# A change to a kernel

A Trainium2 kernel in raw Bass. Each change is traced through the code before it is run; then its result is given, and at the end why.

## The inputs

From the reference program:

~~~python
D_MODEL = 1024
BATCH = 1
SEQ = 256
DEPTH = 2
N_EVEN = (DEPTH + 1) // 2
N_ODD = DEPTH // 2
A_WIDTH = D_MODEL // 2
A_HEADS = 4
A_HEAD_DIM = A_WIDTH // A_HEADS
MLSTM_CHUNK = 128
CONV_WIDTH = 5
B_WIDTH = D_MODEL - A_WIDTH
B_GROUPS = 4
B_GROUP_DIM = B_WIDTH // B_GROUPS
SGU_CHUNK = 128
AB_IN = 4 * A_WIDTH + 4 * A_HEADS + 2 * B_WIDTH
C_HEADS = 16
C_NOPE = 64
C_ROPE = 32
C_V = 64
Q_LORA = 384
KV_LORA = 256
C_IN = Q_LORA + KV_LORA + C_ROPE
ROPE_BASE = 10000.0
Q_BLOCK = 128
D_FF = 4 * D_MODEL
EPS = 1e-6
DEPTH_2 = 1
N_HEADS = 16
HEAD_DIM = D_MODEL // N_HEADS
N_MIXERS = 2
CHUNK = 64
LEFT_CHUNKS = 8
BAND = (LEFT_CHUNKS + 1) * CHUNK
REL_CLIP = 128
N_REL = (CHUNK - 1) + REL_CLIP + 1
D_FF_2 = int(math.ceil(D_MODEL * 8 / 3 / 256) * 256)
N_A_LAYERS = (DEPTH_2 + N_MIXERS - 1) // N_MIXERS
RMS_EPS = 1e-6
_drawn_inputs = setup_inputs
def setup_inputs(seed=0):
    out = dict(first_inputs(seed))
    for name, value in second_inputs(seed + 1).items():
        if name != "x":
            out[name + "_2"] = value
    return out
def setup_inputs(seed=0):
    import zlib
    import numpy as np
    out = dict(_drawn_inputs(seed))
    spreads = {}
    factors = {'ab_norm': 2.903,
     'ab_head_g': 7.141,
     'ab_v_g': 7.022,
     'ab_bs': 7.614,
     'c_norm': 8.0,
     'c_q_g': 8.0,
     'c_kv_g': 8.0,
     'g_pre_mix_2': 3.263,
     'g_post_mix_2': 3.514,
     'g_pre_ffn_2': 3.67,
     'g_post_ffn_2': 4.847}
    for name, (base, spread) in spreads.items():
        noise = np.random.default_rng([zlib.crc32(name.encode()), seed]).standard_normal(out[name].shape)
        drawn = base * np.exp(spread * noise) if base else spread * noise
        out[name] = __import__('jax').numpy.asarray(drawn.astype(out[name].dtype))
    for name, factor in factors.items():
        out[name] = (out[name] * factor).astype(out[name].dtype)
    return out
~~~

## The kernel

This version passes the check below. Parts that the changes do not touch are left out, as marked.

~~~python
import math
from contextlib import ExitStack
import concourse.bass as bass
import numpy as np
from concourse import mybir
F32 = mybir.dt.float32
F32R = mybir.dt.float32r
I32 = mybir.dt.int32
ALU = mybir.AluOpType
ACT = mybir.ActivationFunctionType
AX = mybir.AxisListType
P = 128
D = 1024
KB = D // P
S = 256
TB = S // P
PIECE = 2048
RING = 3
EPS = 1e-6
NEG = -1.0e30
A_W, A_H, A_D, TAPS = 512, 4, 128, 5
PAD = (TAPS - 1) // 2
B_W, B_G = 512, 4
C_H, C_NOPE, C_ROPE, C_V = 16, 64, 32, 64
C_QK = C_NOPE + C_ROPE
HALF = C_ROPE // 2
Q_LORA, KV_LORA = 384, 256
C_IN = Q_LORA + KV_LORA + C_ROPE
CH = 256
D_FF = 4096
FC = D_FF // CH
H2, HD2, CHUNK = 16, 64, 64
REL_CLIP = 128
N_REL = CHUNK - 1 + REL_CLIP + 1
# ... lines 35 to 37 left out
P_QK, P_VA, P_VB, P_U, P_OA, P_AOUT = 0, 4, 6, 8, 10, 12
P_FFN0 = 16
P_CIN = P_FFN0 + 2 * FC
P_UQ = P_CIN + 3
P_UKV = P_UQ + 3
P_COUT = P_UKV + 2
P_FFN1 = P_COUT + 4
P_V2 = P_FFN1 + 2 * FC
P_QK2 = P_V2 + 4
# ... lines 47 to 50 left out
T_AB, T_AMIX, T_FFN0, T_C, T_LAT, T_CMIX, T_FFN1, T_2, T_2MIX, T_GLU = range(10)
T_BANKS = [4, 4, 4, 4, 3, 4, 4, 4, 4, 4]
T_BLOCKS = [8, 8, 8, 8, 5, 8, 8, 8, 8, 8]
VEC = {"ab_norm": 0, "ab_head_g": 8, "ab_bs": 12, "c_norm": 16, "c_q_g": 24, "c_kv_g": 27,
       "ffn_norm": 29, "g_pre_mix_2": 45, "g_pre_ffn_2": 53, "final_norm": 61, "ab_conv": 69}
# ... lines 56 to 67 stand in the diff
X_AT = {"ffn0": 0, "c": 4, "ffn1": 8, "fin": 12, "pre": 16, "glu": 20, "out": 24}
XN_AT = {T_AMIX: 0, T_LAT: 2, T_CMIX: 4, T_2MIX: 8}
PAIRS = {t: (2, 3, 0, 1) if t == T_AMIX else tuple(range(T_BANKS[t])) for t in range(len(T_BANKS))}
# ... lines 71 to 76 left out
def build(nc, d, out):
    ctx = ExitStack()
    with ctx:
        def sb(name, shape, dt=F32):
            return ctx.enter_context(nc.sbuf_tensor(name, shape, dt))
        def sem(name):
            return ctx.enter_context(nc.semaphore(name))
        psum = ctx.enter_context(nc.psum_tensor("psum", [P, 8, 512], F32))
        raw = sb("raw", [P, RING, PIECE])
        w_hi = sb("w_hi", [P, RING, PIECE], F32R)
        w_lo = sb("w_lo", [P, RING, PIECE], F32R)
# ... lines 88 to 94 left out
        g_hi = sb("g_hi", [P, 3, 2 * S], F32R)
        g_lo = sb("g_lo", [P, 3, 2 * S], F32R)
        ident = sb("ident", [P, P])
        mask = sb("mask", [P, 2, P])
        vecs = sb("vecs", [VECS, P])
# ... lines 100 to 105 stand in the diff
        gain2 = sb("gain2", [P, KB])
        r_both = sb("r_both", [P, TB])
        n_stat = sum(v[1] for v in JOBS.values())
        ssq = sb("ssq", [P, n_stat])
        msq = sb("msq", [P, n_stat])
        rstd = sb("rstd", [P, n_stat])
        pos_i = sb("pos_i", [P, TB], I32)
# ... lines 113 to 118 left out
        rel_t = sb("rel_t", [H2, N_REL])
# ... lines 120 to 143 left out
        vb = ca(TB, B_W)
# ... lines 145 to 148 left out
        ws_raw = g_act[:, 2, :].rearrange("p (g t) -> p g t", g=B_G)
        wsT = ca(B_G, P)
        vg_row = ca(B_W)
        gw_raw = ca(KB, 16)
        gb_row = ca(16)
# ... lines 154 to 173 left out
        v_tok = cc(TB, D)
# ... lines 175 to 182 left out
        rp = [xn[:, :, i * S:(i + 1) * S].rearrange("p t (h e) -> p t h e", h=C_H) for i in range(4)]
# ... lines 184 to 195 left out
        fin_row = c2(D)
        pm_row = c2(D)
        pf_row = c2(D)
# ... lines 199 to 210 stand in the diff
        rows2_loaded = sem("rows2_loaded")
        bias_loaded = sem("bias_loaded")
# ... lines 213 to 222 left out
        ss_act = sem("ss_act")
        ss_dve = sem("ss_dve")
        rstd_ready = sem("rstd_ready")
        x_ready = sem("x_ready")
        xn_ready = sem("xn_ready")
# ... lines 228 to 251 left out
        evac_vb = sem("evac_vb")
# ... lines 253 to 258 left out
        unit_done = sem("unit_done")
# ... lines 260 to 264 left out
        trig_ready = sem("trig_ready")
# ... lines 266 to 272 left out
        kfT_rope = sem("kfT_rope")
        krr_zero = sem("krr_zero")
# ... lines 275 to 280 stand in the diff
        qf_ready = sem("qf_ready")
        at_s, at_max, at_exp, at_pt, at_ptsb, at_pv = [
# ... lines 283 to 286 left out
        w_in = d["ab_w_in"][0].rearrange("(k p) n -> p k n", p=P)
# ... lines 288 to 296 left out
        for first, c0 in ((P_VA, 1024), (P_OA, 1536), (P_U, w_uv0), (P_VB, w_uv0 + B_W)):
            for j in range(2):
                SRC[first + j] = cols_of(ab_w, 4 * j, 4 * j + 4, c0, c0 + 512)
        for first, w in ((P_AOUT, d["ab_w_out"][0]), (P_COUT, d["c_w_out"][0]), (P_O2, d["w_o_2"][0])):
# ... lines 301 to 303 left out
        for j, (k0, k1) in enumerate(((0, 3), (3, 6), (6, 8))):
# ... lines 305 to 309 left out
        for j in range(8):
            c0 = (j % 2) * D + (j // 2) * CH
# ... lines 312 to 333 left out
        def bank(b, n=1):
            return psum[:, b:b + n, :].rearrange("p b c -> p (b c)")
# ... lines 336 to 338 left out
        def gain(t, k):
# ... lines 340 to 352 left out
                return gain2[:, k:k + 1]
# ... lines 354 to 359 stand in the diff
            def load(n, slot, src, wide=PIECE, a=None):
                if not (isinstance(n, int) and n < RING):
                    sp.wait_ge(lo_ready, n - RING + 1)
                dst = raw[:, slot, 0:wide].rearrange("p (a b) -> p a b", a=a)
                sp.dma_start(dst, src).then_inc(arrived[slot], 16)
            def load_static(n):
                load(n, n % RING, SRC[n], width(n), SRC[n].shape[1])
# ... lines 367 to 389 left out
                load(n, n % RING, wd[:, 2 * GC - 2:2 * GC, :], a=2)
# ... lines 391 to 397 stand in the diff
                load_static(n)
            ffn(P_FFN1, d["ffn_w1"][1], d["ffn_w2"][1])
            for n in range(P_V2, P_GLU):
                load_static(n)
            glu(P_GLU)
            out_v = out[0].rearrange("(t p) c -> p t c", p=P)
            for tb in range(TB):
                for half in range(2):
                    cs = slice(half * 512, (half + 1) * 512)
                    sp.wait_ge(x_ready, X_AT["out"] + 2 * tb + half + 1)
                    sp.dma_start(out_v[:, tb, cs], x[:, tb, cs]).then_inc(x_stored, 16)
            sp.wait_ge(x_stored, 16 * 2 * TB)
        @block.gpsimd
        def _(pool):
            steps = [0]
            def step(ins):
                steps[0] += 1
                ins.then_inc(pool_step, 1)
                pool.wait_ge(pool_step, steps[0])
# ... lines 417 to 422 left out
            def rms(name):
                c0, n, w = JOBS[name]
                if name in SS_ACT:
                    pool.wait_ge(ss_act, SS_ACT.index(name) + 1)
                else:
                    pool.wait_ge(ss_dve, SS_DVE.index(name) + 1)
# ... lines 429 to 439 left out
            for i in range(HALF):
                ins = pool.memset(freq[:, i:i + 1], float(np.float32(10000.0) ** np.float32(-i / HALF)))
            ins.then_inc(consts_ready, 1)
            rms("vb")
# ... lines 444 to 450 stand in the diff
                             krT[C_NOPE:C_QK, :].unsqueeze(1).to_broadcast([C_ROPE, C_H, S])).then_inc(kfT_rope, 1)
            for name in ("ffn10", "ffn11", "fin0", "fin1", "pre0", "pre1"):
                if name == "ffn10":
# ... lines 454 to 457 left out
                    pool.dma_start(fin_row, d["final_norm"].partition_broadcast(P)).then_inc(rows2_loaded, 16)
                    pool.dma_start(pm_row, d["g_post_mix_2"][0].partition_broadcast(P)).then_inc(rows2_loaded, 16)
                    pool.dma_start(pf_row, d["g_post_ffn_2"][0].partition_broadcast(P)).then_inc(rows2_loaded, 16)
# ... lines 461 to 466 left out
        def _(act):
            steps = [0]
            def step(ins):
                steps[0] += 1
                ins.then_inc(act_step, 1)
                act.wait_ge(act_step, steps[0])
            def hi(n):
                if n >= PIECES:
                    return
                act.wait_ge(arrived[n % RING], 16 * (n // RING + 1))
                if n >= RING:
                    act.wait_ge(piece_used, n - RING + 1)
                for dst, src in zip(views(n, w_hi, False), views(n, raw, True)):
                    ins = act.activation(dst, src, ACT.Copy)
                ins.then_inc(hi_ready, 1)
            def hi_loop(n0, i):
# ... lines 483 to 485 left out
                act.activation(w_hi[:, slot, :], raw[:, slot, :], ACT.Copy).then_inc(hi_ready, 1)
            def turn(t, *part_of):
                part_of = part_of or (None,)
                for at, q in list(enumerate(PAIRS[t]))[slice(*part_of)]:
                    act.wait_ge(turned, t_base(t) + at + 1)
                    for k in range(2 * q, min(2 * q + 2, T_BLOCKS[t])):
                        g = gain(t, k)
                        ins = act.activation(h_hi[:, k, :], bank(4 + q)[:, (k % 2) * S:(k % 2 + 1) * S], ACT.Copy,
                                             scale=1.0 if g is None else g)
                    ins.then_inc(h_hi_ready, 1)
            sums = [0]
            def squares(src, c, scale=1.0):
                if sums[0]:
                    act.wait_ge(ss_act, sums[0])
                sums[0] += 1
                act.activation(junk[:, 0:src.shape[-1]], src, ACT.Square, scale=scale,
                               accum_out=ssq[:, c:c + 1]).then_inc(ss_act, 1)
            def squares_x(jobs, x_at):
                for tb in range(TB):
                    act.wait_ge(x_ready, x_at + 2 * tb + 2)
                    squares(x[:, tb, :], JOBS[jobs[tb]][0])
            def row_out(n, b):
                act.wait_ge(row_spread, n + 1)
                act.activation(r_row[:, :], bank(b)[:, 0:S], ACT.Copy).then_inc(row_ready, 1)
# ... lines 510 to 543 stand in the diff
                squares(x[:, tb, :], JOBS["ab0"][0] + tb)
            hi(1)
            hi(2)
            act.wait_ge(vecs_turned, 2)
            act.activation(wsT[:, :, :], bank(1).rearrange("p (g t) -> p g t", g=B_G), ACT.Copy)
            act.activation(cols[:, KB:], bank(3)[:, KB:VECS], ACT.Copy).then_inc(cols_ready, 1)
# ... lines 550 to 560 left out
            act.wait_ge(rstd_ready, JOB_AT["ab1"] + 1)
            hi(P_VA + RING)
            silu(0)
            act.wait_ge(piece_used, P_VA + 2)
            for tb in range(TB):
                act.activation(v_ext[:, tb, :, 0:A_D], bank(4 + tb).rearrange("p (h e) -> p h e", h=A_H), ACT.Copy,
                               scale=rs(f"ab{tb}"))\
# ... lines 568 to 571 left out
            act.activation(a_col[:, :, :], tc[:, 0], ACT.Copy).then_inc(gcols_ready, 1)
            act.activation(e_col[:, :, :], tc[:, 1], ACT.Exp, scale=-1.0).then_inc(gcols_ready, 1)
            act.wait_ge(gcols_ready, 2)
# ... lines 575 to 586 stand in the diff
                if u >= 2:
# ... lines 588 to 590 left out
                at = back * A_H + h
# ... lines 592 to 599 left out
            act.wait_ge(piece_used, P_U + 2)
# ... lines 601 to 608 left out
            act.wait_ge(piece_used, P_OA + 2)
# ... lines 610 to 650 left out
            act.wait_ge(rstd_ready, JOB_AT["c1"] + 1)
            for j in range(2):
                hi(P_CIN + j + RING)
            for tb in range(TB):
                if tb == 0:
                    act.wait_ge(cin_half, 1)
# ... lines 657 to 663 stand in the diff
                act.wait_ge(piece_used, P_UQ + j + 1)
                for tb in range(TB):
                    ins = act.activation(q_tok[:, tb, j * 512:(j + 1) * 512], bank(2 * j + tb), ACT.Copy,
                                         scale=float(C_QK) ** -0.5)
                ins.then_inc(evac_q, 1)
                if j == 0:
                    act.wait_ge(krr_turned, 1)
                    act.activation(krT[C_NOPE:C_QK, :], psum[C_NOPE:C_QK, 7, 0:S], ACT.Copy).then_inc(krT_ready, 1)
                hi(P_UQ + j + RING)
            for j in range(2):
                act.wait_ge(piece_used, P_UKV + j + 1)
# ... lines 675 to 686 stand in the diff
                    act.wait_ge(at_pt[0], h - 1)
                for qb in range(2):
                    ins = act.activation(prob[:, h % 2, qb * S:(qb + 1) * S], bank(4 + h % 2)[:, qb * S:(qb + 1) * S],
# ... lines 690 to 704 stand in the diff
                for tb in range(TB):
                    act.activation(v2[:, tb, n * 512:(n + 1) * 512], bank(2 * n + tb), ACT.Copy,
                                   scale=r_both[:, tb:tb + 1]).then_inc(evac_v2, 1)
                hi(P_V2 + 2 * n + 1 + RING)
                if n == 0:
                    hi(P_V2 + 2 + RING)
            def copy_pt(h):
# ... lines 712 to 714 left out
                act.activation(probT2[:, h % 2, :], bank(4 + h % 2)[:, 0:3 * P], ACT.Copy).then_inc(at_ptsb[1], 1)
# ... lines 716 to 723 left out
            for j in range(8):
                if j >= 2:
                    exp2(2 * j - 4)
                    if j > 2:
# ... lines 728 to 740 stand in the diff
                    if tb == 0:
                        act.wait_ge(acc_half, stage + 1)
                    else:
                        act.wait_ge(piece_used, last + 1)
                    squares(bank(2 * tb, 2), JOBS[jobs[tb]][0], pre[tb])
# ... lines 746 to 754 left out
            def glu_hi(c, r):
                act.wait_ge(mul_out, hb + c + 1)
                act.activation(g_hi[:, r, :], g_mul[:, r, :], ACT.Copy).then_inc(g_hi_ready, 1)
# ... lines 758 to 780 left out
        def _(dve):
            steps = [0]
            def step(ins):
                steps[0] += 1
                ins.then_inc(dve_step, 1)
                dve.wait_ge(dve_step, steps[0])
            def lo(n):
                if n >= PIECES:
                    return
                dve.wait_ge(hi_ready, n + 1)
                for dst, src, high in zip(views(n, w_lo, False), views(n, raw, True), views(n, w_hi, False)):
                    ins = dve.tensor_tensor(dst, src, high, ALU.subtract)
                ins.then_inc(lo_ready, 1)
# ... lines 794 to 798 left out
            def turn(t, *part_of):
                part_of = part_of or (None,)
                for at, q in list(enumerate(PAIRS[t]))[slice(*part_of)]:
                    dve.wait_ge(h_hi_ready, t_base(t) + at + 1)
                    for k in range(2 * q, min(2 * q + 2, T_BLOCKS[t])):
                        g = gain(t, k)
                        ins = dve.scalar_tensor_tensor(
                            out=h_lo[:, k, :], in0=bank(4 + q)[:, (k % 2) * S:(k % 2 + 1) * S],
                            scalar=1.0 if g is None else g, in1=h_hi[:, k, :], op0=ALU.mult, op1=ALU.subtract)
                    ins.then_inc(h_lo_ready, 1)
            def rs(name, i=0):
                c = JOBS[name][0] + i
                return rstd[:, c:c + 1]
            def rs_wait(name):
                dve.wait_ge(rstd_ready, JOB_AT[name] + 1)
            def acc_wait(stage, last, tb):
                if tb == 0:
                    dve.wait_ge(acc_half, stage + 1)
                else:
                    dve.wait_ge(piece_used, last + 1)
            def residual(stage, last, jobs=None):
                for tb in range(TB):
                    if jobs:
                        rs_wait(jobs[tb])
                    acc_wait(stage, last, tb)
# ... lines 824 to 833 left out
            step(dve.memset(v_ext[:, :, :, A_D:A_D + 1], 1.0))
# ... lines 835 to 848 stand in the diff
                                               scalar=rs(f"ab{tb}"), in1=gb_row.rearrange("p (a b) -> p a b", a=2),
                                               op0=ALU.mult, op1=ALU.add)
            step(ins)
# ... lines 852 to 858 stand in the diff
            step(dve.tensor_scalar(nsel[0:A_H, :, :],
                                   ident[0:A_H, 0:A_H].unsqueeze(2).to_broadcast([A_H, A_H, P]), -1.0, None, ALU.mult))
            dve.wait_ge(gate_ln, 1)
            dve.scalar_tensor_tensor(out=fg, in0=fg, scalar=0.0, in1=g_ln[:, :, :], op0=ALU.min, op1=ALU.subtract)\
                .then_inc(gates_ready, 1)
            dve.wait_ge(row_ready, 1)
            def qk_out(j):
                dve.wait_ge(piece_used, P_QK + j + 1)
# ... lines 867 to 871 left out
            def conv(j):
                b0 = 2 * QK_ORDER[j]
                for t in range(TAPS):
                    for b in (b0, b0 + 1):
                        dst, src, w = qk_conv[:, b, :], qk_pad[:, b, t:t + S], col("ab_conv", 8 * t + b)
                        if t == 0:
                            ins = dve.tensor_scalar(dst, src, w, None, ALU.mult)
                        else:
                            ins = dve.scalar_tensor_tensor(out=dst, in0=src, scalar=w, in1=dst,
                                                           op0=ALU.mult, op1=ALU.add)
                        if t < TAPS - 1:
                            steps[0] += 1
                            ins.then_inc(dve_step, 1)
                            dve.wait_ge(dve_step, steps[0] - (b == b0))
                        elif b == b0:
                            step(ins)
                ins.then_inc(conv_done, 1)
# ... lines 889 to 897 left out
            step(dve.tensor_tensor_scan(cumf[0:A_H, 1, ::-1], one, rows[:, 1, 1, ::-1], 0.0, ALU.mult, ALU.add))
            step(dve.tensor_tensor(a_row[0:A_H, :, :], rows[:, :, 0, :], cumf[0:A_H, :, :], ALU.subtract))
            step(dve.tensor_tensor_scan(m_row[0:A_H, 0, :], a_row[0:A_H, 0, :], a_row[0:A_H, 0, :], 0.0,
                                        ALU.max, ALU.max))
            step(dve.tensor_tensor_scan(m_row[0:A_H, 1, ::-1], a_row[0:A_H, 1, ::-1], a_row[0:A_H, 1, ::-1], 0.0,
# ... lines 903 to 911 stand in the diff
            lo(7)
            lo(8)
            conv(3)
            lo(9)
            lo(10)
            dve.wait_ge(evac_vb, 2)
# ... lines 918 to 920 left out
            c0 = JOBS["vb"][0]
            dve.tensor_reduce(ssq[:, c0:c0 + 8], sq_g, AX.X, ALU.add).then_inc(ss_dve, 1)
# ... lines 923 to 933 left out
            def unit_out(u):
# ... lines 935 to 951 left out
                ins.then_inc(unit_done, 1)
                dve.wait_ge(unit_done, u + 1)
            dve.wait_ge(gcols_ready, 2)
            for u in range(2 * A_H):
                weigh(u)
                if u == 1:
# ... lines 958 to 963 stand in the diff
                                      ALU.mult).then_inc(vbn_ready, 1)
# ... lines 965 to 982 left out
            c1 = JOBS["ha"][0]
            dve.tensor_reduce(ssq[:, c1:c1 + 8], sq_g, AX.X, ALU.add).then_inc(ss_dve, 1)
            turn(T_AMIX, 0, 2)
            rs_wait("ha")
# ... lines 987 to 1044 left out
            ffn(P_FFN0, 0, T_FFN0, ("ffn00", "ffn01"), 1)
            dve.memset(krr[:, :, 0:C_NOPE], 0.0).then_inc(krr_zero, 1)
# ... lines 1047 to 1098 stand in the diff
                                bank((6, 7, 0, 1)[n % 4])[0:C_QK, :].rearrange("p (h t) -> p h t", h=2))\
                    .then_inc(evac_k2, 1)
# ... lines 1101 to 1109 left out
            def mixed(g, banks, hd, sums, inv, exped, pv):
# ... lines 1111 to 1114 left out
                for qb in range(TB):
                    dve.tensor_tensor(xn[:, qb, g * 512:(g + 1) * 512].rearrange("p (h e) -> p h e", h=8),
                                      bank(banks[qb]).rearrange("p (h e) -> p h e", h=8),
                                      inv[:, qb, hs].unsqueeze(2).to_broadcast([P, 8, hd]), ALU.mult)\
                        .then_inc(xn_ready, 1)
            for h in range(C_H + 1):
# ... lines 1121 to 1123 left out
                    pt_out(h - 1)
                if h == 10:
# ... lines 1126 to 1136 stand in the diff
                for half in range(2):
                    cs = slice(half * 512, (half + 1) * 512)
                    dve.scalar_tensor_tensor(out=x[:, tb, cs], in0=x[:, tb, cs], scalar=rs(f"fin{tb}"),
                                             in1=fin_row[:, cs], op0=ALU.mult, op1=ALU.mult).then_inc(x_ready, 1)
            rs_wait("pre1")
            c0, c1 = JOBS["fin0"][0], JOBS["pre0"][0]
            dve.tensor_tensor(r_both[:, :], rstd[:, c0:c0 + TB], rstd[:, c1:c1 + TB], ALU.mult)\
# ... lines 1144 to 1150 stand in the diff
            def bias_max(h):
                dve.wait_ge(at_s[1], h + 1)
# ... lines 1153 to 1159 left out
            for j in range(8):
                if j >= 2:
                    bias_max(2 * j - 4)
                dve.wait_ge(piece_used, P_QK2 + j + 1)
                dst = (kT2 if j % 2 else qT2)[:, 2 * (j // 2):2 * (j // 2) + 2, :]
                dve.scalar_tensor_tensor(out=dst, in0=bank(6 + j % 2).rearrange("p (b t) -> p b t", b=2),
                                         scalar=1.0 if j % 2 else float(HD2) ** -0.5,
                                         in1=r_row[:, :].unsqueeze(1).to_broadcast([P, 2, S]),
# ... lines 1168 to 1181 stand in the diff
                    dve.wait_ge(ss_act, SS_ACT.index(jobs[tb]) + 1)
                    step(dve.scalar_tensor_tensor(out=xn[:, tb, :], in0=bank(2 * tb, 2), scalar=pre[tb],
                                                  in1=row, op0=ALU.mult, op1=ALU.mult))
                for tb in range(TB):
                    rs_wait(jobs[tb])
                    for half in range(2):
                        cs = slice(half * 512, (half + 1) * 512)
                        dve.scalar_tensor_tensor(out=x[:, tb, cs], in0=xn[:, tb, cs], scalar=rs(jobs[tb]),
                                                 in1=x[:, tb, cs], op0=ALU.mult, op1=ALU.add).then_inc(x_ready, 1)
# ... lines 1191 to 1193 left out
            rs_wait("glu1")
            diagonal([rs("glu0"), rs("glu1")])
            hb, first = 2 * FC, P_GLU
            def glu_scale(c, r, n_gate):
                dve.wait_ge(piece_used, n_gate + 1)
# ... lines 1199 to 1201 left out
            def glu_mul(c, r, n_up):
                dve.wait_ge(act_out, hb + c + 1)
                dve.wait_ge(piece_used, n_up + 1)
# ... lines 1205 to 1235 left out
        def _(pe):
# ... lines 1237 to 1240 left out
            def h_block(k, tb=None):
                if tb is None:
                    return h_hi[:, k, :], h_lo[:, k, :]
                return h_hi[:, k, tb * P:(tb + 1) * P], h_lo[:, k, tb * P:(tb + 1) * P]
            def split(n):
                pe.wait_ge(lo_ready, n + 1)
            def turn(t, x_at=None, parts=None):
                n = T_BLOCKS[t]
                if x_at is not None:
                    parts = [(tb, 4 * g, 4 * g + 4, 2 * tb + g + 1) for tb in range(TB) for g in range(2)]
                elif parts is None:
                    parts = [(tb, 0, n, tb + 1) for tb in range(TB)]
                for tb, k0, k1, count in parts:
                    if t == T_AB:
                        pe.wait_ge(x_loaded[tb], 16)
                    elif x_at is not None:
                        pe.wait_ge(x_ready, x_at + count)
                    elif count is None:
                        pe.wait_ge(sgu_read, 2)
                    else:
                        pe.wait_ge(xn_ready, XN_AT[t] + count)
                    for k in range(k0, k1):
                        at = (k % 2) * S + tb * P
                        ins = pe.transpose(bank(4 + k // 2)[:, at:at + P],
                                           (x if x_at is not None else xn)[:, tb, k * P:(k + 1) * P], ident[:, :])
                        if tb == TB - 1 and (k % 2 or k == n - 1):
                            ins.then_inc(turned, 1)
# ... lines 1268 to 1270 left out
            def stationary_slice(slot, t, b, i, first_use=False):
                wh = w_hi[:, slot, :].rearrange("p (k c) -> p k c", k=KB)
                wl = w_lo[:, slot, :].rearrange("p (k c) -> p k c", k=KB)
                f = i // 2
                for k in range((i % 2) * KB // 2, (i % 2 + 1) * KB // 2):
                    if first_use and f == 0 and k % 2 == 0:
                        h_wait(t, k)
                    ins = product(bank(b)[:, f * S:(f + 1) * S],
                                  (wh[:, k, f * P:(f + 1) * P], wl[:, k, f * P:(f + 1) * P]),
                                  h_block(k), k == 0, k == KB - 1)
                if i == 3:
                    ins.then_inc(piece_used, 1)
            def stationary(slot, t, b, first_use=False):
                for i in range(4):
                    stationary_slice(slot, t, b, i, first_use)
            def moving_slice(first, j, banks, i, t=None):
# ... lines 1287 to 1295 left out
                if i == 3:
                    ins.then_inc(piece_used, 1)
            def moving(first, banks, t=None):
# ... lines 1299 to 1305 stand in the diff
                    for k in range(2):
                        for h in range(2):
                            ins = product(bank(2 * tb + h), act_of(k, tb),
                                          (wh[:, k, h * 512:(h + 1) * 512], wl[:, k, h * 512:(h + 1) * 512]),
# ... lines 1310 to 1322 stand in the diff
                    ins = pe.matmul(bank(b)[:, tb * P:(tb + 1) * P], ones[:, :], diag[:, tb, :], start=True, stop=True)
                ins.then_inc(row_spread, 1)
            pe.wait_ge(ident_ready, 1)
            pe.wait_ge(norm_loaded, 16)
# ... lines 1327 to 1334 stand in the diff
                    ins = product(bank(7)[:, 16 * tb:16 * tb + 16], h_block(k, tb), (gw_hi[:, k, :], gw_lo[:, k, :]),
                                  k == 0, k == KB - 1)
            ins.then_inc(gates_done, 1)
            spread_row(0, 6)
            pe.wait_ge(ws_loaded, 16)
            for g in range(B_G):
                pe.transpose(bank(1)[:, g * P:(g + 1) * P], ws_raw[:, g, :], ident[:, :])
            pe.wait_ge(vecs_loaded, 16 * (len(VEC) - 1))
            pe.transpose(bank(3)[:, 0:VECS], vecs[:, :], ident[0:VECS, 0:VECS]).then_inc(vecs_turned, 1)
# ... lines 1344 to 1369 left out
            def spread_m(u):
# ... lines 1371 to 1377 left out
                whole, half = (((0, 256), (384, 512)), ((256, 512), (0, 128)))[back]
# ... lines 1379 to 1437 left out
            for j in range(2):
                for i in range(4):
# ... lines 1440 to 1442 left out
                    if 2 * j + i // 2 < 3 and i % 2:
# ... lines 1444 to 1452 stand in the diff
                split(first)
                stationary(first % RING, t, 4, True)
# ... lines 1455 to 1511 left out
            for j in range(2):
# ... lines 1513 to 1521 left out
                if j == 1:
                    pe.wait_ge(evac_q, 3)
# ... lines 1524 to 1527 left out
                ins.then_inc(piece_used, 1)
            pe.wait_ge(q_roped, 2)
            pe.wait_ge(evac_k2, 1)
            pe.wait_ge(evac_vc, 1)
            for n in range(8):
# ... lines 1533 to 1542 left out
                                           q_tok[:, tb, h * C_QK:(h + 1) * C_QK], ident[:, :])
# ... lines 1544 to 1550 stand in the diff
                    pe.wait_ge(at_exp[0], h - 1)
# ... lines 1552 to 1690 left out
~~~

## The check

Each version is built for the chip and then run in the instruction-level simulator with its race detector on. The run must end, and the outputs must be finite and agree with the reference within bounds. A version can fail by a data race, a semaphore race, a deadlock, NaN or inf, wrong values, a read of memory that it has not written, or a refusal by the build. The simulator fills memory that was never written with NaN and refuses most reads of bytes that still belong to an earlier tile.

## Change 1, to the kernel above

~~~diff
--- before.py
+++ after.py
@@ -56,12 +56,13 @@
 VECS = 69 + TAPS * KB
 JOBS = {}
 for _name, _n, _w in [("ab0", 1, D), ("ab1", 1, D), ("vb", 8, 128), ("ha", 8, 128), ("ffn00", 1, D), ("ffn01", 1, D),
-                      ("c0", 1, D), ("c1", 1, D), ("cq", 2, Q_LORA), ("ckv", 2, KV_LORA), ("ffn10", 1, D),
+                      ("c0", 1, D), ("c1", 1, D), ("cq0", 1, Q_LORA), ("ckv0", 1, KV_LORA),
+                      ("cq1", 1, Q_LORA), ("ckv1", 1, KV_LORA), ("ffn10", 1, D),
                       ("ffn11", 1, D), ("fin0", 1, D), ("fin1", 1, D), ("pre0", 1, D), ("pre1", 1, D),
                       ("pm0", 1, D), ("pm1", 1, D), ("glu0", 1, D), ("glu1", 1, D), ("pf0", 1, D), ("pf1", 1, D)]:
     JOBS[_name] = (sum(v[1] for v in JOBS.values()), _n, _w)
 JOB_AT = {name: i for i, name in enumerate(JOBS)}
-SS_ACT = ["ab0", "ab1", "ffn00", "ffn01", "c0", "c1", "cq0", "ckv0", "cq", "ckv", "ffn10", "ffn11", "fin0", "fin1",
+SS_ACT = ["ab0", "ab1", "ffn00", "ffn01", "c0", "c1", "cq0", "ckv0", "cq1", "ckv1", "ffn10", "ffn11", "fin0", "fin1",
           "pre0", "pre1", "pm0", "pm1", "glu0", "glu1", "pf0", "pf1"]
 SQUARED = ("ffn00", "ffn01", "ffn10", "ffn11")
 SS_DVE = ["vb", "ha"]
@@ -100,6 +101,7 @@
         cols = sb("cols", [P, VECS])
         mhalf = sb("mhalf", [P, 8])
         mone = sb("mone", [P, 1])
+        exp_warm = sb("exp_warm", [P, 1])
         ones = sb("ones", [P, P])
         diag = sb("diag", [P, TB, P])
         r_row = sb("r_row", [P, S])
@@ -199,12 +201,16 @@
         arrived = [sem(f"arrived{i}") for i in range(RING)]
         hi_ready = sem("hi_ready")
         lo_ready = sem("lo_ready")
+        hi_half = sem("hi_half")
+        lo_half = sem("lo_half")
         piece_used = sem("piece_used")
         x_loaded = [sem(f"x_loaded{tb}") for tb in range(TB)]
         norm_loaded = sem("norm_loaded")
         vecs_loaded = sem("vecs_loaded")
         ws_loaded = sem("ws_loaded")
+        gw_loaded = sem("gw_loaded")
         ab_small = sem("ab_small")
+        vg_loaded = sem("vg_loaded")
         pos_loaded = sem("pos_loaded")
         rel_loaded = sem("rel_loaded")
         rel_stored = sem("rel_stored")
@@ -275,6 +281,7 @@
         evac_k = sem("evac_k")
         evac_k2 = sem("evac_k2")
         evac_vc = sem("evac_vc")
+        evac_vc1 = sem("evac_vc1")
         evac_q = sem("evac_q")
         q_roped = sem("q_roped")
         qf_turned = sem("qf_turned")
@@ -354,6 +361,17 @@
             if t == T_GLU:
                 return col("g_pre_ffn_2", k)
             return None
+        def load_vec(engine, name):
+            r0, v = VEC[name], d[name]
+            if name == "ab_conv":
+                v = v[0].rearrange("w (k p) -> (w k) p", p=P)
+            elif name == "ab_bs":
+                v = v[0]
+            elif name == "final_norm":
+                v = v.rearrange("(k p) -> k p", p=P)
+            else:
+                v = v.rearrange("l (k p) -> (l k) p", p=P)
+            return engine.dma_start(vecs[r0:r0 + v.shape[0], :], v)
         block = ctx.enter_context(nc.Block())
         @block.sync
         def _(sp):
@@ -391,7 +409,20 @@
             x_v = d["x"][0].rearrange("(t p) c -> p t c", p=P)
             for tb in range(TB):
                 sp.dma_start(x[:, tb, :], x_v[:, tb, :]).then_inc(x_loaded[tb], 16)
-            for n in range(P_FFN0):
+            for n in range(RING):
+                load_static(n)
+            sp.dma_start(gb_row, d["ab_gate_b"][0].partition_broadcast(P)).then_inc(ab_small, 16)
+            sp.dma_start(ws_raw[:, :, :], d["ab_ws"][0].rearrange("g t s -> t g s")).then_inc(ws_loaded, 16)
+            for name in VEC:
+                if name != "ab_norm":
+                    load_vec(sp, name).then_inc(vecs_loaded, 16)
+            for n in range(RING, RING + 3):
+                load_static(n)
+            sp.dma_start(vg_row, d["ab_v_g"][0].partition_broadcast(P)).then_inc(vg_loaded, 16)
+            sp.dma_start(pos_i[:, :], d["positions"][0].rearrange("(t p) -> p t", p=P),
+                         allow_slow_non_contiguous=True).then_inc(pos_loaded, 16)
+            sp.dma_start(rel_t[:, :], d["rel_bias_2"][0]).then_inc(rel_loaded, 16)
+            for n in range(RING + 3, P_FFN0):
                 load_static(n)
             ffn(P_FFN0, d["ffn_w1"][0], d["ffn_w2"][0])
             for n in range(P_CIN, P_FFN1):
@@ -444,7 +475,7 @@
             rms("ha")
             pool.wait_ge(rel_built, 1)
             pool.dma_start(rel_dram.ap(), rel_ext[:, :].unsqueeze(1).to_broadcast([H2, P, EXT])).then_inc(rel_stored, 16)
-            for name in ("ffn00", "ffn01", "c0", "c1", "cq", "ckv"):
+            for name in ("ffn00", "ffn01", "c0", "c1", "cq0", "ckv0", "cq1", "ckv1"):
                 rms(name)
             pool.wait_ge(krT_ready, 1)
             pool.tensor_copy(kfT[C_NOPE:C_QK, 0:C_H, :],
@@ -510,34 +541,17 @@
             def rs(name, i=0):
                 c = JOBS[name][0] + i
                 return rstd[:, c:c + 1]
-            def load_vec(name):
-                r0, v = VEC[name], d[name]
-                if name == "ab_conv":
-                    v = v[0].rearrange("w (k p) -> (w k) p", p=P)
-                elif name == "ab_bs":
-                    v = v[0]
-                elif name == "final_norm":
-                    v = v.rearrange("(k p) -> k p", p=P)
-                else:
-                    v = v.rearrange("l (k p) -> (l k) p", p=P)
-                return act.dma_start(vecs[r0:r0 + v.shape[0], :], v)
-            load_vec("ab_norm").then_inc(norm_loaded, 16)
-            act.dma_start(gw_raw[:, :, :], w_in[:, :, 4 * A_W:4 * A_W + 16]).then_inc(ab_small, 16)
-            for name in list(VEC)[::-1]:
-                if name != "ab_norm":
-                    load_vec(name).then_inc(vecs_loaded, 16)
-            act.dma_start(ws_raw[:, :, :], d["ab_ws"][0].rearrange("g t s -> t g s")).then_inc(ws_loaded, 16)
-            act.dma_start(gb_row, d["ab_gate_b"][0].partition_broadcast(P)).then_inc(ab_small, 16)
-            act.dma_start(vg_row, d["ab_v_g"][0].partition_broadcast(P)).then_inc(ab_small, 16)
-            act.dma_start(pos_i[:, :], d["positions"][0].rearrange("(t p) -> p t", p=P),
-                          allow_slow_non_contiguous=True).then_inc(pos_loaded, 16)
-            act.dma_start(rel_t[:, :], d["rel_bias_2"][0]).then_inc(rel_loaded, 16)
+            load_vec(act, "ab_norm").then_inc(norm_loaded, 16)
+            act.dma_start(gw_raw[:, :, :], w_in[:, :, 4 * A_W:4 * A_W + 16]).then_inc(gw_loaded, 16)
             act.wait_ge(vecs_turned, 1)
             act.activation(cols[:, 0:KB], bank(0)[:, 0:KB], ACT.Copy).then_inc(cols_ready, 1)
             act.wait_ge(cols_ready, 1)
             turn(T_AB)
-            hi(0)
-            act.wait_ge(ab_small, 48)
+            act.wait_ge(arrived[0], 16)
+            for c in range(2):
+                cs = slice(c * PIECE // 2, (c + 1) * PIECE // 2)
+                act.activation(w_hi[:, 0, cs], raw[:, 0, cs], ACT.Copy).then_inc((hi_half, hi_ready)[c], 1)
+            act.wait_ge(gw_loaded, 16)
             act.activation(gw_hi[:, :, :], gw_raw[:, :, :], ACT.Copy).then_inc(gw_hi_ready, 1)
             for tb in range(TB):
                 act.wait_ge(x_loaded[tb], 16)
@@ -575,12 +589,12 @@
             silu(1)
             hi(P_VB + RING)
             act.wait_ge(piece_used, P_VB + 2)
+            for tb in range(TB):
+                act.activation(vb[:, tb, :], bank(tb), ACT.Gelu_apprx_tanh, scale=rs(f"ab{tb}"))\
+                    .then_inc(evac_vb, 1)
             hi(P_VB + 1 + RING)
             silu(2)
             silu(3)
-            for tb in range(TB):
-                act.activation(vb[:, tb, :], bank(tb), ACT.Gelu_apprx_tanh, scale=rs(f"ab{tb}"))\
-                    .then_inc(evac_vb, 1)
             def decay_of(u):
                 h, back = u // 2, u % 2
                 act.wait_ge(spread, u + 1)
@@ -657,7 +671,7 @@
                 else:
                     act.wait_ge(piece_used, P_CIN + 3)
                 for name, c0, w in (("cq", 0, Q_LORA), ("ckv", Q_LORA, KV_LORA)):
-                    squares(bank(2 * tb, 2)[:, c0:c0 + w], JOBS[name][0] + tb, rs(f"c{tb}"))
+                    squares(bank(2 * tb, 2)[:, c0:c0 + w], JOBS[f"{name}{tb}"][0], rs(f"c{tb}"))
             turn(T_LAT)
             hi(P_CIN + 2 + RING)
             for j in range(3):
@@ -675,12 +689,16 @@
                 act.activation(kfT[0:C_NOPE, 8 * j:8 * j + 8:2, :],
                                bank((6, 2)[j], 2)[0:C_NOPE, :].rearrange("p (h t) -> p h t", h=4), ACT.Copy)\
                     .then_inc(evac_k, 1)
-                hi(P_UKV + j + RING)
+            act.wait_ge(evac_q, 3)
+            for half in range(TB):
+                ins = act.activation(v_tok[:, half, 512:], bank(4 + half), ACT.Copy)
+            ins.then_inc(evac_vc1, 1)
             for n in range(1, 8, 2):
                 act.wait_ge(qf_turned, n + 1)
                 act.activation(qfT[0:C_QK, 2 * n:2 * n + 2, :],
                                bank((6, 7, 0, 1)[n % 4])[0:C_QK, :].rearrange("p (h t) -> p h t", h=2), ACT.Copy)\
                     .then_inc(qf_ready, 1)
+            act.activation(exp_warm[:, :], mone[:, :], ACT.Exp)
             for h in range(C_H):
                 act.wait_ge(at_max[0], h + 1)
                 if h >= 2:
@@ -690,15 +708,15 @@
                                          ACT.Exp, bias=nmax[:, qb, h:h + 1], accum_out=psm[:, qb, h:h + 1])
                 ins.then_inc(at_exp[0], 1)
             turn(T_CMIX)
-            for j in range(3):
+            for j in range(-2, 3):
                 hi(P_COUT + j + RING)
             ffn(P_FFN1, FC, T_FFN1, ("ffn10", "ffn11"), X_AT["ffn1"])
             turn(T_2)
             hi(P_V2 + RING - 1)
             squares_x(("fin0", "fin1"), X_AT["fin"])
+            hi(P_V2 + RING)
             squares_x(("pre0", "pre1"), X_AT["pre"])
             row_out(1, 5)
-            hi(P_V2 + RING)
             for n in range(2):
                 act.wait_ge(piece_used, P_V2 + 2 * n + 2)
                 act.wait_ge(r_both_ready, 1)
@@ -728,13 +746,14 @@
                         copy_pt(2 * j - 5)
                     exp2(2 * j - 3)
                     copy_pt(2 * j - 4)
-                hi(P_QK2 + j + RING)
+                if j < 7:
+                    hi(P_QK2 + j + RING)
             for h in range(12, H2):
                 exp2(h)
                 copy_pt(h - 1)
             copy_pt(H2 - 1)
             turn(T_2MIX)
-            for j in range(3):
+            for j in range(-1, 3):
                 hi(P_O2 + j + RING)
             def squares_acc(stage, last, jobs, pre):
                 for tb in range(TB):
@@ -835,14 +854,20 @@
             step(dve.memset(ones_row[0:A_H, :], 1.0))
             dve.wait_ge(cols_ready, 1)
             turn(T_AB)
-            lo(0)
+            for c in range(2):
+                cs = slice(c * PIECE // 2, (c + 1) * PIECE // 2)
+                dve.wait_ge((hi_half, hi_ready)[c], 1)
+                dve.tensor_tensor(w_lo[:, 0, cs], raw[:, 0, cs], w_hi[:, 0, cs], ALU.subtract)\
+                    .then_inc((lo_half, lo_ready)[c], 1)
             dve.wait_ge(gw_hi_ready, 1)
             dve.tensor_tensor(gw_lo[:, :, :], gw_raw[:, :, :], gw_hi[:, :, :], ALU.subtract).then_inc(gw_ready, 1)
             dve.wait_ge(ident_ready, 1)
             rs_wait("ab1")
             diagonal([rs("ab0"), rs("ab1")])
             lo(1)
+            lo(2)
             dve.wait_ge(gates_done, 1)
+            dve.wait_ge(ab_small, 16)
             for tb in range(TB):
                 ins = dve.scalar_tensor_tensor(out=gates[:, 2 * tb:2 * tb + 2, :],
                                                in0=bank(7)[:, 16 * tb:16 * tb + 16].rearrange("p (a b) -> p a b", a=2),
@@ -852,7 +877,6 @@
             fg = gates[:, :, A_H:2 * A_H]
             dve.scalar_tensor_tensor(out=g_abs[:, :, :], in0=fg, scalar=-1.0, in1=fg, op0=ALU.mult, op1=ALU.max)\
                 .then_inc(gate_abs, 1)
-            lo(2)
             dve.wait_ge(cols_ready, 2)
             dve.tensor_tensor(gain2[:, :], cols[:, VEC["final_norm"]:VEC["final_norm"] + KB],
                               cols[:, VEC["g_pre_mix_2"]:VEC["g_pre_mix_2"] + KB], ALU.mult)
@@ -903,9 +927,9 @@
                                         ALU.max, ALU.max))
             dve.tensor_tensor(mt_row[0:A_H, :, :], cumf[0:A_H, :, :], m_row[0:A_H, :, :], ALU.add)\
                 .then_inc(rows_ready, 1)
-            conv(1)
             qk_out(2)
             lo(5)
+            conv(1)
             qk_out(3)
             lo(6)
             conv(2)
@@ -958,6 +982,7 @@
                     lo(P_U + RING)
                 if u == 2:
                     rs_wait("vb")
+                    dve.wait_ge(vg_loaded, 16)
                     step(dve.tensor_tensor(groups, groups,
                                            rstd[:, c0:c0 + 8].unsqueeze(2).to_broadcast([P, 8, 128]), ALU.mult))
                     dve.tensor_tensor(vb[:, :, :], vb[:, :, :], vg_row.unsqueeze(1).to_broadcast([P, TB, B_W]),
@@ -1047,52 +1072,48 @@
             turn(T_C)
             for j in range(-1, 2):
                 lo(P_CIN + j + RING)
-            dve.wait_ge(piece_used, P_CIN + 3)
-            def rope(lo_half, hi_half, out_lo, out_hi, cos, sin, t):
-                dve.tensor_tensor(t[0], lo_half, cos, ALU.mult)
-                dve.tensor_tensor(t[1], hi_half, sin, ALU.mult)
-                dve.tensor_tensor(t[2], lo_half, sin, ALU.mult)
-                step(dve.tensor_tensor(t[3], hi_half, cos, ALU.mult))
+            def rope(first, second, out_lo, out_hi, cos, sin, t):
+                dve.tensor_tensor(t[0], first, cos, ALU.mult)
+                dve.tensor_tensor(t[1], second, sin, ALU.mult)
+                dve.tensor_tensor(t[2], first, sin, ALU.mult)
+                step(dve.tensor_tensor(t[3], second, cos, ALU.mult))
                 dve.tensor_tensor(out_lo, t[0], t[1], ALU.subtract)
                 return dve.tensor_tensor(out_hi, t[2], t[3], ALU.add)
-            for name, c0, w in (("cq", 0, Q_LORA), ("ckv", Q_LORA, KV_LORA)):
-                rs_wait(name)
-                if name == "cq":
-                    dve.wait_ge(ss_act, SS_ACT.index("ckv") + 1)
-                for tb in range(TB):
+            kr = psum[:, :, :].rearrange("p (t b) c -> p t (b c)", b=2)[:, 0:TB, Q_LORA + KV_LORA:C_IN]
+            for tb in range(TB):
+                rs_wait(f"ckv{tb}")
+                for name, c0, w in (("cq", 0, Q_LORA), ("ckv", Q_LORA, KV_LORA)):
                     ins = dve.tensor_scalar(xn[:, tb, c0:c0 + w], bank(2 * tb, 2)[:, c0:c0 + w], rs(f"c{tb}"),
-                                            rs(name, tb), ALU.mult, ALU.mult)
-                    if name == "ckv":
-                        ins.then_inc(xn_ready, 1)
-            kr = psum[:, :, :].rearrange("p (t b) c -> p t (b c)", b=2)[:, 0:TB, Q_LORA + KV_LORA:C_IN]
-            dve.wait_ge(trig_ready, 1)
-            for tb in range(TB):
+                                            rs(f"{name}{tb}"), ALU.mult, ALU.mult)
+                ins.then_inc(xn_ready, 1)
                 ins = dve.tensor_scalar(krs[:, tb, :], kr[:, tb, :], rs(f"c{tb}"), None, ALU.mult)
             step(ins)
+            dve.wait_ge(trig_ready, 1)
             rope(krs[:, :, 0:HALF], krs[:, :, HALF:], krr[:, :, C_NOPE:C_NOPE + HALF], krr[:, :, C_NOPE + HALF:],
                  trig[:, 0], trig[:, 1], rk).then_inc(krr_ready, 1)
             turn(T_LAT)
             lo(P_CIN + 2 + RING)
-            for j in range(3):
+            for j in range(2):
                 lo(P_UQ + j + RING)
             dve.wait_ge(turned, t_base(T_LAT) + 3)
             qv = q_tok[:, :, :].rearrange("p t (h e) -> p t h e", h=C_H)
             cs = [trig[:, i].unsqueeze(2).to_broadcast([P, TB, C_H, HALF]) for i in range(2)]
             dve.wait_ge(evac_q, 3)
             for tb in range(TB):
-                ins = rope(qv[:, tb, :, C_NOPE:C_NOPE + HALF], qv[:, tb, :, C_NOPE + HALF:],
-                           qv[:, tb, :, C_NOPE:C_NOPE + HALF], qv[:, tb, :, C_NOPE + HALF:],
-                           cs[0][:, tb], cs[1][:, tb], [t[:, tb] for t in rp])
-                ins.then_inc(q_roped, 1)
-                j = tb
-                dve.wait_ge(piece_used, P_UKV + j + 1)
-                for half in range(TB):
-                    ins = dve.tensor_copy(v_tok[:, half, j * 512:(j + 1) * 512], bank((0, 4)[j] + half))
-                ins.then_inc(evac_vc, 1)
+                rope(qv[:, tb, :, C_NOPE:C_NOPE + HALF], qv[:, tb, :, C_NOPE + HALF:],
+                     qv[:, tb, :, C_NOPE:C_NOPE + HALF], qv[:, tb, :, C_NOPE + HALF:],
+                     cs[0][:, tb], cs[1][:, tb], [t[:, tb] for t in rp]).then_inc(q_roped, 1)
+            for j in range(2):
+                if j == 0:
+                    dve.wait_ge(piece_used, P_UKV + j + 1)
+                    for half in range(TB):
+                        ins = dve.tensor_copy(v_tok[:, half, j * 512:(j + 1) * 512], bank((0, 4)[j] + half))
+                    ins.then_inc(evac_vc, 1)
                 dve.wait_ge(evac_k, j + 1)
                 dve.tensor_copy(kfT[0:C_NOPE, 8 * j + 1:8 * j + 8:2, :],
                                 bank((6, 2)[j], 2)[C_NOPE:P, :].rearrange("p (h t) -> p h t", h=4)).then_inc(evac_k2, 1)
-                lo(P_UKV + j + RING)
+                if j == 0:
+                    lo(P_UQ + 2 + RING)
             for n in range(0, 8, 2):
                 dve.wait_ge(qf_turned, n + 1)
                 dve.tensor_copy(qfT[0:C_QK, 2 * n:2 * n + 2, :],
@@ -1126,11 +1147,12 @@
                     mixed(0, (0, 2), C_V, psm, pinv, at_exp[0], at_pv[0])
             mixed(1, (1, 3), C_V, psm, pinv, at_exp[0], at_pv[0])
             turn(T_CMIX)
-            for j in range(3):
+            for j in range(-2, 3):
                 lo(P_COUT + j + RING)
             residual(2, P_COUT + 3)
             ffn(P_FFN1, FC, T_FFN1, ("ffn10", "ffn11"), 3)
             turn(T_2)
+            lo(P_V2 + RING - 1)
             dve.wait_ge(rows2_loaded, 48)
             for tb in range(TB):
                 rs_wait(f"fin{tb}")
@@ -1144,7 +1166,7 @@
                 .then_inc(r_both_ready, 1)
             dve.wait_ge(r_both_ready, 1)
             diagonal([r_both[:, tb:tb + 1] for tb in range(TB)])
-            for j in range(-1, 4):
+            for j in range(4):
                 lo(P_V2 + j + RING)
             dve.wait_ge(bias_ready, 1)
             dve.wait_ge(row_ready, 2)
@@ -1168,14 +1190,15 @@
                                          op0=ALU.mult, op1=ALU.mult).then_inc(evac_qk2, 1)
                 if j >= 2:
                     bias_max(2 * j - 3)
-                lo(P_QK2 + j + RING)
                 if 2 * j - 3 == 9:
                     mixed(0, (0, 1), HD2, psm2, pinv2, at_exp[1], at_pv[1])
+                if j < 7:
+                    lo(P_QK2 + j + RING)
             for h in range(12, H2):
                 bias_max(h)
             mixed(1, (0, 1), HD2, psm2, pinv2, at_exp[1], at_pv[1])
             turn(T_2MIX)
-            for j in range(3):
+            for j in range(-1, 3):
                 lo(P_O2 + j + RING)
             def post_norm(jobs, pre, row):
                 for tb in range(TB):
@@ -1299,7 +1322,7 @@
                 for j in range(2):
                     for i in range(4):
                         moving_slice(first, j, banks, i, t)
-            def out_piece(act_of, n_slot, first, last):
+            def out_piece(act_of, n_slot, first, last, between=None):
                 wh = w_hi[:, n_slot, :].rearrange("p (k c) -> p k c", k=2)
                 wl = w_lo[:, n_slot, :].rearrange("p (k c) -> p k c", k=2)
                 for tb in range(TB):
@@ -1310,13 +1333,16 @@
                                           first and k == 0, last and k == 1)
                     if last and tb == 0:
                         ins.then_inc(acc_half, 1)
+                    if between and tb == 0:
+                        between()
                 ins.then_inc(piece_used, 1)
-            def out_product(first, t, js=range(4)):
+            def out_product(first, t, js=range(4), between=None):
                 for j in js:
                     k0 = 2 * PAIRS[t][j]
                     split(first + j)
                     h_wait(t, k0)
-                    out_piece(lambda k, tb: h_block(k0 + k, tb), (first + j) % RING, j == 0, j == 3)
+                    out_piece(lambda k, tb: h_block(k0 + k, tb), (first + j) % RING, j == 0, j == 3,
+                              between if j == js[-1] else None)
             def spread_row(n, b):
                 pe.wait_ge(diag_ready, 2 * n + 2)
                 for tb in range(TB):
@@ -1327,8 +1353,12 @@
             pe.transpose(bank(0)[:, 0:KB], vecs[0:KB, :], ident[0:KB, 0:KB]).then_inc(vecs_turned, 1)
             turn(T_AB, 0)
             pe.wait_ge(cols_ready, 1)
-            split(P_QK)
-            stationary(P_QK % RING, T_AB, 0, True)
+            for i in range(4):
+                if i == 0:
+                    pe.wait_ge(lo_half, 1)
+                if i == 1:
+                    split(P_QK)
+                stationary_slice(P_QK % RING, T_AB, 0, i, True)
             pe.wait_ge(gw_ready, 1)
             for tb in range(TB):
                 for k in range(KB):
@@ -1444,9 +1474,10 @@
                         unit_step(5 + 2 * j + i // 2)
             pe.wait_ge(evac_oa, 2)
             turn(T_AMIX, parts=[(0, 4, 8, None), (1, 4, 8, None)])
-            out_product(P_AOUT, T_AMIX, range(2))
-            pe.wait_ge(unit_done, 2 * A_H)
-            turn(T_AMIX, parts=[(0, 0, 4, 1), (1, 0, 4, 2)])
+            def turn_heads():
+                pe.wait_ge(unit_done, 2 * A_H)
+                turn(T_AMIX, parts=[(0, 0, 4, 1), (1, 0, 4, 2)])
+            out_product(P_AOUT, T_AMIX, range(2), turn_heads)
             out_product(P_AOUT, T_AMIX, range(2, 4))
             def ffn(first, hb, t, x_at):
                 turn(t, x_at)
@@ -1544,7 +1575,7 @@
                 ins.then_inc(qf_turned, 1)
             pe.wait_ge(qf_ready, 4)
             pe.wait_ge(evac_k2, 6)
-            pe.wait_ge(evac_vc, 2)
+            pe.wait_ge(evac_vc1, 1)
             pe.wait_ge(kfT_rope, 1)
             def c_scores(h):
                 if h >= 2:
~~~

### Trace

1. Inventory, in diff order.
 - `JOBS`/`SS_ACT`: `cq`, `ckv` become per-block jobs. The statistic column total is unchanged.
 - New `exp_warm` [P,1]; semaphores `hi_half`, `lo_half`, `gw_loaded`, `vg_loaded`, `evac_vc1`.
 - `load_vec` is shared; most small loads move from ACT to SP.
 - Piece 0 is split in halves; `lo(2)` moves up; gate bias gets its own wait.
 - `vb` evacuation moves before `silu(2)`; `conv(1)` follows `lo(5)`.
 - Latent normalisation runs per block; the second half of `v_tok` moves to ACT.
 - `hi`/`lo` calls shift around the COUT, V2 and O2 pieces.
 - PE: piece 0 is sliced; `turn_heads` runs inside an output piece; `evac_vc1` replaces `evac_vc` 2.

2. Statistics. ACT runs tb=0: cq0, ckv0, then tb=1: cq1, ckv1, matching `SS_ACT` positions 6 to 9. Pool runs `rms` in the same order, which is also the order of `JOB_AT`. Old cq and ckv took 2+2 columns, the new ones 1+1+1+1. Counts agree.

3. Small loads. `ab_small` used to collect gw, gb and vg (48). Now gw has `gw_loaded` 16 on ACT before `gw_hi`. gb has `dve.wait_ge(ab_small, 16)` before `gates`, and vg has `dve.wait_ge(vg_loaded, 16)` before `vg_row` is read. One DMA feeds each, so 16 means fully landed, as the Trainium skill's DMA page requires. `vecs_loaded` still gets len(VEC)-1 increments of 16.

4. Can the SP order stall? Loads 3, 4, 5 wait for `lo_ready` 1, 2, 3, and the position and relative-bias loads stand behind them. `lo(2)` needs `hi(2)`, which ACT issues after the `ab0`/`ab1` squares and before `vecs_turned` 2. DVE needs `rs_wait("ab1")` first. Pool's early lines are left out, so whether it reads positions before that job is not visible. In the printed lines, vector rows 8 onward precede load 3, so PE's `vecs_loaded` wait does not depend on `lo`.

5. Split piece 0. Columns 0:1024 of the view (k=8, c=256) are k=0..3. `stationary_slice` i=0 uses f=0, k=0..3; i=1 uses k=4..7. PE waits `lo_half` 1 at i=0 and `split(0)`, that is `lo_ready` 1, at i=1. DVE half 0 waits `hi_half`, half 1 waits `hi_ready`, so both w_hi and w_lo are covered. SP reload of slot 0 waits `lo_ready` 1, after both DVE halves on that strict FIFO queue. What `views` does for this piece is left out; the flat halves agree with the consumer's k-by-c view.

6. `lo(2)` before `gates_done`: is there a loop? PE's gates need `gw_ready` and piece 0; `lo(2)` needs `hi_ready` 3, and ACT's path there has no wait on the gates. None. `qk_out(2)` and `lo(5)` before `conv(1)`: ACT issues hi in index order, and hi(7) precedes `silu(0)`, so `hi(5)` does not wait on `conv_done` 2. The `vb` Gelu keeps its `piece_used` P_VB+2 wait in front.

7. Latent block. The removed waits were `piece_used` P_CIN+3 and the ss_act wait on ckv. Could DVE meet ACT in a bank? DVE tb=0 reads banks 0,1 after `rs_wait("ckv0")`, which follows both ACT squares of those banks. ACT then works in banks 2,3, where PE finished before ACT's `piece_used` wait. DVE tb=1 follows `ckv1`, so the same chain covers it. `xn_ready` still rises once per block, on ckv, behind cq. The rope columns sit in bank 1 for tb=0; PE's `cin_half` placement is left out. `step(ins)` after both `krs` writes precedes `rope`.

8. v_tok. Old DVE j=1 read banks 4,5. Now ACT reads them after `piece_used` P_UKV+2, met in its own j=1 trip. PE scores write banks 4+h%2 only after `evac_vc1` 1, which rides on the last copy. DVE's j=1 drops the piece wait, but `evac_k` 2 comes from ACT after that piece. It reads partitions 64..127 of banks 2,3 after ACT's read of 0..63. q transposes to banks 6,7,0,1 keep `evac_k2` 1 and `evac_vc` 1. `evac_k2` still totals 2+4=6. Both ropes use separate tb slices of `rp`, and `q_roped` reaches 2.

9. Piece order around COUT. P_COUT=P_UKV+2. DVE does P_UKV, P_UKV+1, P_COUT, then from j=-2 P_COUT+1..P_COUT+5; ACT does the same. `hi(P_COUT+1)` needs `piece_used` P_COUT-1 and `hi(P_COUT+2)` needs P_COUT, both met by UKV. `hi(P_COUT+3)` needs piece P_COUT, already split. No gap and no circle.

10. `exp_warm`: an SBUF-to-SBUF Exp of `mone`, written and never read. The writer of `mone` is left out; the read itself stands far into the kernel, after many cross-engine waits.

11. V2. `hi(P_V2+3)` now waits `piece_used` P_V2+1 before the pre squares. If PE did `spread_row` of that norm before piece P_V2, PE would wait on pre, and ACT on PE. PE's order there is left out. The printed lines give piece P_V2 its weights from the preceding ffn and its activations from `turn(T_2)`, both before the pre squares, so nothing printed closes a loop. The sequence V2+2, +3..+6, then P_QK2+3=V2+7 is unbroken on both engines.

12. QK2/O2. j stops at 6 (P_QK2+9); P_QK2+10 becomes P_O2-1+3, in order if QK2 has its eight pieces. Moving `lo` after `mixed(0)` at j=6 delays only P_QK2+9, while piece P_QK2+7 was split at j=4, so PE's eight QK2 pieces do not need it.

13. `turn_heads`. For j=1, tb=0 finishes into banks 0,1, then transposes go to banks 4,5, then tb=1 into 2,3. Does a transpose clear an open sum? The skill's PSUM page confines clearing to the written bank, and 4,5 are not among the accumulators. `turned` still rises 2 then 2. Its waits, `unit_done` 8 and `xn_ready` 1,2, come from DVE. `piece_used` P_AOUT+2 now follows them; a circle would need DVE to wait on that piece before the heads' `xn`. The visible order is `turn(T_AMIX, 0, 2)`, `rs_wait("ha")`, with the next lines left out.

14. Weighing. No printed line gives a failure. The riskiest new access is ACT's read of banks 4,5 into `v_tok`, closed by `pe.wait_ge(evac_vc1, 1)` and ACT's own piece wait. The remaining risk is a deadlock at V2 or `turn_heads`, resting on unseen order. The forecast is a pass.

Verdict before the run: it passes the check (chance of passing: 77 in 100).

### Result

The version passed the check.

## Why change 1 passed

A near version failed with a data race:

~~~text
PsumBankConflict: PSUM bank conflict (core 0): DVE READ(psum) and the earlier Activation READ(psum) both use PSUM bank 0, partitions 0-31, and nothing orders them: the earlier instruction is Activation instruction #166 and engine DVE is only synchronized with Activation instructions through #165.
Prior Instruction I-830 : ACT Activation wait:S[ss_act]>=7 out=[dt.float32@junk_set:[[1024, 128], [1, 256]], dt.float32@ssq_set+23:[[38, 128], [1, 1]]] in=[dt.float32@psum_set+384:[[4096, 128], [1, 256]], 0, dt.float32@rstd_set+20:[[38, 128], [1, 1]], 0] func=ActivationFunctionType.Square  update:S[ss_act]++1
[cut]
~~~

From that version to this one:

~~~diff
--- before.py
+++ after.py
@@ -1082,6 +1082,6 @@
             kr = psum[:, :, :].rearrange("p (t b) c -> p t (b c)", b=2)[:, 0:TB, Q_LORA + KV_LORA:C_IN]
             for tb in range(TB):
+                rs_wait(f"ckv{tb}")
                 for name, c0, w in (("cq", 0, Q_LORA), ("ckv", Q_LORA, KV_LORA)):
-                    rs_wait(f"{name}{tb}")
                     ins = dve.tensor_scalar(xn[:, tb, c0:c0 + w], bank(2 * tb, 2)[:, c0:c0 + w], rs(f"c{tb}"),
                                             rs(f"{name}{tb}"), ALU.mult, ALU.mult)
~~~

The likeliest break is the latent block. DVE now normalises one token block while ACT's `squares` may still be running, so a wait that is too early lets both engines read the same bank. For tb=0, "cq" covers columns 0:384 and "ckv" 384:640 of `bank(0, 2)`, so the ckv square also reads the last 128 columns of bank 0.

The near version waited `rs_wait(f"{name}{tb}")` inside the name loop. After cq0's rstd, DVE could read bank 0 while ACT ran ckv0. The message shows that ACT read: `psum_set+384`, 256 elements, `ssq_set+23` (ckv0's column), `wait:S[ss_act]>=7`, where cq0 supplies count 7. The DVE instruction is cut off; it is likely the cq `tensor_scalar` of tb=0.

Here `rs_wait(f"ckv{tb}")` precedes both reads. Pool's `rms` for ckv0 waits for `ss_act` 8, set by that square, and Pool runs cq0 before ckv0, so both scales are ready. ACT's tb=1 squares use banks 2 and 3. In the kernel before, `dve.wait_ge(ss_act, SS_ACT.index("ckv") + 1)` protected the reads.

The deciding rule is in the message and the Trainium skill's PSUM page: two engines may not access one bank and quadrant at once, reads against reads and disjoint columns included.

The trace in hindsight. The forecast was right. Step 7 decided it: DVE tb=0 reads banks 0,1 "after `rs_wait("ckv0")`, which follows both ACT squares of those banks", exactly the order the near version lacked. Step 14 named ACT's read of banks 4,5 as the riskiest access instead, which is a ranking and not a wrong fact. Steps 4, 6, 11 and 13 leaned on left-out Pool, ACT, PE or DVE lines; the pass settles in the simulator the stall doubts at the SP loads, at `hi(P_V2 + RING)` and at `turn_heads`. Whether any of these holds on a chip was not run.

To carry over. When a whole-stage wait is replaced by per-block waits, map each slice to its PSUM banks and wait for the last other-engine read of every shared bank, not just for the value consumed.
